# A change to a kernel

A Trainium2 kernel in raw Bass. Each change is traced through the code before it is run; then its result is given, and at the end why.

## The inputs

From the reference program:

~~~python
D_MODEL = 1024
BATCH = 1
SEQ = 256
DEPTH = 2
N_META = 16
N_A = DEPTH // 2
N_B = DEPTH - N_A
N_HEADS = 8
HEAD_DIM = D_MODEL // N_HEADS
D_FF = 2816
CONV_WIDTH = 3
BLOCK = 128
PAD = (-N_META) % BLOCK
LN_EPS = 1e-5
DEEPNORM_ALPHA = (2 * DEPTH) ** 0.25
DEEPNORM_BETA = (8 * DEPTH) ** -0.25
NEG_INF = -1e30
DEPTH_2 = 1
PAD_2 = BLOCK - N_META
EPS = 1e-6
NEG = -1e30
SSD_INNER = 2 * D_MODEL
SSD_HEADDIM = 64
SSD_HEADS = SSD_INNER // SSD_HEADDIM
SSD_GROUPS = 4
SSD_HPG = SSD_HEADS // SSD_GROUPS
SSD_STATE = 128
SSD_CONV = 4
SSD_XBC = SSD_INNER + 2 * SSD_GROUPS * SSD_STATE
ATT_HEADS = 16
ATT_KV_HEADS = 2
ATT_HEADDIM = 64
ATT_GQ = ATT_HEADS // ATT_KV_HEADS
WINDOW = 128
ATT_Q = ATT_HEADS * ATT_HEADDIM
ATT_KV = ATT_KV_HEADS * ATT_HEADDIM
REL_BUCKETS = 32
REL_MAX_DIST = 128
FFN_CONV = 3
N_BRANCH = 2
IN_WIDTHS = (SSD_INNER, SSD_XBC, SSD_HEADS, ATT_Q, ATT_KV, ATT_KV, D_MODEL, D_MODEL)
_drawn_inputs = setup_inputs
def setup_inputs(seed=0):
    out = dict(first_inputs(seed))
    for name, value in second_inputs(seed + 1).items():
        if name != "x":
            out[name + "_2"] = value
    return out
def setup_inputs(seed=0):
    import zlib
    import numpy as np
    out = dict(_drawn_inputs(seed))
    spreads = {}
    factors = {'ssd_conv_b_2': 7.92, 'attn_sinks_2': 8.0, 'gate_b_2': 2.719, 'ffn_conv_b_2': 8.0}
    for name, (base, spread) in spreads.items():
        noise = np.random.default_rng([zlib.crc32(name.encode()), seed]).standard_normal(out[name].shape)
        drawn = base * np.exp(spread * noise) if base else spread * noise
        out[name] = __import__('jax').numpy.asarray(drawn.astype(out[name].dtype))
    for name, factor in factors.items():
        out[name] = (out[name] * factor).astype(out[name].dtype)
    return out
~~~

## The kernel

This version passes the check below. Parts that the changes do not touch are left out, as marked.

~~~python
import math
from contextlib import ExitStack
import numpy as np
import concourse.bass as bass
from concourse import mybir
from concourse.alu_op_type import AluOpType as ALU
F32 = mybir.dt.float32
F32R = mybir.dt.float32r
ACT = mybir.ActivationFunctionType
AX = mybir.AxisListType
T = 272
NMETA = 16
# ... lines 13 to 24 left out
def constants():
    ident = np.eye(128, dtype=np.float32)
    causal = np.where(np.arange(128)[None, :] <= np.arange(128)[:, None], 0.0, NEG).astype(np.float32)
    cm = np.concatenate([np.zeros((128, 144), np.float32), causal], axis=1)
    tri = (np.arange(128)[None, :] >= np.arange(128)[:, None]).astype(np.float32)
# ... lines 30 to 37 left out
    both = np.concatenate([dm, db])
# ... lines 39 to 54 left out
        self.after = 0
class Plan:
    def __init__(self):
        self.units, self.groups, self.at = [], {}, {}
        self.rate, self.credit, self.pending = 2, 0.0, 0
# ... lines 60 to 62 left out
        self.bank = {}
    def queue(self, n):
        self.pending += n
# ... lines 66 to 121 left out
        G.after = self.advance(1)
# ... lines 123 to 134 left out
def woven(steps, also):
    for i, _ in enumerate(steps):
        also(i)
        yield
def idle(n):
    for _ in range(n):
        yield
def program(nc, A, out, scratch):
    ctx = ExitStack()
    with ctx:
        build(nc, A, out, scratch, ctx)
def build(nc, A, out, scratch, ctx):
    def sb(stack, name, shape, dt=F32):
        return stack.enter_context(nc.sbuf_tensor(name, shape, dt))
    def sem(name):
        return ctx.enter_context(nc.semaphore(name))
    NR, NH, LA = 6, 4, 3
    with ExitStack() as st:
# ... lines 153 to 155 left out
    H = sb(ctx, "H", [128, KD, T])
# ... lines 157 to 160 left out
    ident, identR = sb(ctx, "ident", [128, 128]), sb(ctx, "identR", [128, 128], F32R)
    mean1, mean5 = sb(ctx, "mean1", [128, 128]), sb(ctx, "mean5", [128, 128])
    cm, tri = sb(ctx, "cm", [128, T]), sb(ctx, "tri", [128, 432])
    RS, LNV, cc = sb(ctx, "RS", [128, T]), sb(ctx, "LNV", [128, T]), sb(ctx, "cc", [128, 4])
    PS = [ctx.enter_context(nc.psum_tensor(f"ps{i}", [128, 512], F32)) for i in range(8)]
    b1, cstk = ExitStack(), ExitStack()
    WF, FB, RB = sb(b1, "WF", [128, KD, 8]), sb(b1, "FB", [8, 1]), sb(b1, "RB", [32, 16])
    with ExitStack() as st:
        UL = sb(st, "UL", [128, KD, T], F32R)
    XC = sb(b1, "XC", [128, KD, T])
    prow = XC[:, 0:2, :].rearrange("p a c -> p (a c)")[:, 0:512].rearrange("p (a c) -> p a c", a=4)
    X0, X1, X2 = sb(cstk, "X0", [16, D]), sb(cstk, "X1", [128, D]), sb(cstk, "X2", [128, D])
    cstk.close()
# ... lines 174 to 179 stand in the diff
    def ffn_memory(f):
        with ExitStack() as st:
            HH.append(sb(st, f"HH{f}", [128, KF, T], F32R))
            HL.append(sb(st, f"HL{f}", [128, KF, T], F32R))
            SG.append([sb(st, f"SG{f}{i}", [128, 2, T]) for i in range(2)])
    ffn_memory(0)
    with ExitStack() as st:
# ... lines 187 to 190 left out
    fg = ExitStack()
# ... lines 192 to 199 left out
    XM, SMK = rf[0:16, 0:1024], rf[0:16, 1024:1024 + WS]
    HOT = SQ[0:32, :, :].rearrange("p a c -> p (a c)")[:, 0:WS]
    GC = CB[1][:, 256:256 + T]
    ffn_memory(2)
    class Softmax:
        def __init__(self, st, name):
            self.SS = [sb(st, f"{name}SS{i}", [128, 432]) for i in range(2)]
            self.P = [sb(st, f"{name}P{i}", [128, 432]) for i in range(3)]
            self.PT0, self.PT1, self.PT2 = (sb(st, f"{name}PT{i}", [128, n]) for i, n in enumerate((T, 256, 128)))
            self.MX, self.NM, self.SM, self.RC = ([sb(st, f"{name}{x}{i}", [128, 3]) for i in range(2)]
                                                  for x in ("MX", "NM", "SM", "RC"))
    with ExitStack() as st:
# ... lines 212 to 218 left out
    b2 = ExitStack()
    ma = ExitStack()
    GA = sb(ma, "GA", [128, KD, NV])
    with ExitStack() as st:
        ZS = sb(st, "ZS", [128, 16, NV])
# ... lines 224 to 235 stand in the diff
        B1, B0 = sb(st, "B1", [128, 16, 16]), sb(st, "B0", [16, 16, 16])
        QR = [sb(st, f"QR{i}", [128, T]) for i in range(8)]
        KZ = [[sb(st, f"KZ{p}{g}", [128, T]) for g in range(2)] for p in range(2)]
        VV, VN = sb(st, "VV", [128, T]), sb(st, "VN", [128, 3, 128])
        sw = Softmax(st, "sw")
    with ExitStack() as st:
        YB = sb(st, "YB", [128, 16, NV])
    YL = sb(ma, "YL", [128, 16, NV], F32R)
    with ExitStack() as st:
        BC = sb(st, "BC", [128, 8, T])
    with ExitStack() as st:
        GS = sb(st, "GS", [128, 8, T])[:, :, 0:NV]
        CBM = sb(st, "CBM", [128, 4, 432])
        CY = [sb(st, f"CY{i}", [128, 2, T]) for i in range(4)]
# ... lines 250 to 254 left out
    ma.close()
    NO = T - NMETA
    with ExitStack() as st:
        UT2 = sb(st, "UT2", [128, KD, T])
        FH, FL = sb(st, "FH", [128, KF, NO], F32R), sb(st, "FL", [128, KF, NO], F32R)
        OT, FN, SQF = sb(st, "OT", [128, 2, D]), sb(st, "FN", [128, 4, NO]), sb(st, "SQF", [128, 3, NO])
# ... lines 261 to 264 left out
    s_x, s_c, s_p, s_f, s_b, s_d, s_out = (sem(f"dma_{n}") for n in ("x", "c", "p", "f", "b", "d", "out"))
# ... lines 266 to 270 left out
    s_hx, s_h, s_hm, s_h2 = sem("hx"), sem("h"), sem("hm"), sem("h2")
# ... lines 272 to 277 left out
    s_qa = sem("qa")
# ... lines 279 to 286 left out
    s_oh, s_ol, s_ah, s_al = sem("oh"), sem("ol"), sem("ah"), sem("al")
    s_sq2, s_sum, s_ut = sem("sq2"), sem("sum"), sem("ut")
    s_kz0, s_kz = sem("kz0"), sem("kz")
    s_z2, s_gk, s_gg, s_zs, s_ga = sem("z2"), sem("gk"), sem("gg"), sem("zs"), sem("ga")
    s_dc, s_csz, s_sp2, s_dt, s_na, s_nega, s_cum2 = (sem(n) for n in ("dc", "csz", "sp2", "dt", "na", "nega", "cum2"))
    s_csh, s_csl, s_dT, s_dtt = sem("csh"), sem("csl"), sem("dT"), sem("dtt")
# ... lines 293 to 330 left out
    P = Plan()
# ... lines 332 to 334 left out
        P.ring = (0, 2, 4)
# ... lines 336 to 343 left out
        P.ring = (0, 2)
# ... lines 345 to 348 left out
        P.rate, P.credit = 4, 0.01
    def plan_root(i):
        assert P.pending in (10, 47, 19), P.pending
        P.run(("rs", i), 1)
        P.rate, P.credit = 3, 0.0
    P.credit = -6.0
    P.queue(12)
# ... lines 356 to 369 left out
    P.queue(34)
# ... lines 371 to 376 left out
    P.rate = 24
    plan_kv(0)
    P.drain("kv0")
    P.rate = 6
    for j in range(4):
# ... lines 382 to 386 left out
        P.queue(pipeline_steps(2 * j, 8) + pipeline_steps(2 * j + 1, 8))
    P.queue(sum(pipeline_steps(h, 8) for h in (8, 9, 10)))
    P.run("o", pipeline_steps(6, 8) + pipeline_steps(7, 8) + 1)
    P.rate = 16
    for j in range(4):
        P.group(("o", j), A["attn_w_o"][0], KD, 256 * j, 2, two(s_res, 32 + 2 * j),
                ((0, 6), (6, 2)) if j == 0 else None)
        P.rate = 2
# ... lines 395 to 416 stand in the diff
    P.drain("swa")
    P.queue(16)
    P.rate = 6
    for j in range(4):
        P.group(("ya", j), A["w_attn_branch_2"][0], KD, 256 * j, 2, two(s_ga, 2 * j))
    P.drain("ya")
    P.rate = 2
    for j in range(4):
        P.group(("bc", j), W_IN, KD, X_0 + 2048 + 256 * j, 2, two(s_ctap, 6 * j + 4), queue=1)
    P.queue(5)
    def ssd_steps(c):
        return 3 + (c > 1) + 2 * (c % 2 == 0 and c < 14) + (c > 5 and (c - 6) % 4 < 3)
    P.credit, P.rate, P.pool = -1.0, 8, (2,)
    for j in range(8):
        P.group(("xs", j), W_IN, KD, X_0 + 256 * j, 2, two(s_ctap, 6 * (4 + j) + 4))
        if j == 0:
            P.drain("cb")
            P.credit, P.rate = -4.0, 11.5
            P.queue(2)
        else:
            P.queue(ssd_steps(2 * j - 2) + ssd_steps(2 * j - 1))
    P.queue(ssd_steps(14) + ssd_steps(15) + 12)
    P.rate = 12
# ... lines 440 to 442 left out
    P.rate = 2
    for j in range(4):
        P.group(("ys", j), A["w_ssd_branch_2"][0], 16, 256 * j, 2, two(s_m1, 2 * j))
    for j in range(4):
        P.group(("out2", j), A["w_out_2"][0], KD, 256 * j, 2, two(s_h2, 2 * j), queue=1)
    P.drain("out2")
    P.ring, P.pool = (0, 2, 4), ()
# ... lines 450 to 452 left out
    P.ring, P.rate = (0, 2), 8
    for j in range(4):
        G = P.group(("fd", j), A["w_ffn_out_2"][0], KF, 256 * j, 2, two(s_h2, 8 + 2 * j), queue=4)
# ... lines 456 to 470 left out
    def src3(ps, n, sl=None):
        return ps.rearrange("p (a c) -> p a c", a=n)
# ... lines 473 to 482 left out
    def pe_norm(e, i, n0, more=0):
# ... lines 484 to 486 left out
        e.wait_ge(s_qa, 4 * (0, 1, 2, 2, 3)[i] + 4)
# ... lines 488 to 496 left out
    def pe_ln(e, i, n0, res):
# ... lines 498 to 500 left out
        for j in range(4):
            yield
            for k in (2 * j, 2 * j + 1):
                if k != 3 and k != 5 and k != 7:
                    e.wait_ge(s_sq, 5 * i + (1, 2, 3, 0, 4, 0, 5)[k])
                e.matmul(var, mean1[:], SQ[:, k % 4, n0:T], start=k == 0, stop=k == 7).then_inc(s_var, 1)
# ... lines 507 to 520 left out
    def pe_fa(e, h):
        if h < 8:
# ... lines 523 to 547 left out
            for t, (k0, k1) in enumerate(QT):
                tr = e.transpose(PS[6][0:k1 - k0, 128 * t:128 * t + 128], v[:, k0:k1], ident[:])
# ... lines 550 to 576 left out
    def pe_swa(e, h):
# ... lines 578 to 604 left out
        if 0 <= h - 2 < 16:
            if h > 2:
                e.wait_ge(s_p6, 16 + 2 * (h - 3) + 2)
            else:
                e.wait_ge(s_dtt, 5)
# ... lines 610 to 642 left out
    def pe_steps(e):
        for t in range(4):
# ... lines 645 to 650 left out
            e.transpose(PS[6][:, 0:n], prow[0:n, t, :], ident[0:n, 0:n]).then_inc(s_pt, 1)
# ... lines 652 to 656 left out
        for k in range(KD):
            if k == 0:
                e.wait_ge(s_f, 48)
            e.wait_ge(s_h, 16 + k + 1)
            mm = e.matmul(PS[6][0:8, 0:T], WF[:, k, :], H[:, k, :], start=k == 0, stop=k == KD - 1)
# ... lines 662 to 666 left out
        for i in (1, 2):
            q0, q1 = QT[i]
            tr = e.transpose(PS[6][0:q1 - q0, 8 * i:8 * i + 8], GC[0:8, q0:q1], ident[0:8, 0:8])
        tr.then_inc(s_gt, 1)
# ... lines 671 to 673 left out
        for k in range(KD):
            tr = e.transpose(PS[6][:, 16 * k:16 * k + 16], XM[:, k * 128:(k + 1) * 128], ident[0:16, 0:16])
        tr.then_inc(s_mt, 1)
# ... lines 677 to 679 left out
        e.matmul(PS[7][0:16, 0:MSTRIP], RB[:], HOT[:, STRIP:], start=True, stop=True).then_inc(s_st, 1)
        yield
        yield from pe_ln(e, 3, NMETA, True)
        for h in range(11):
# ... lines 684 to 709 stand in the diff
        for h in range(19):
            yield from pe_swa(e, h)
        yield from idle(16 + 4)
        for g in range(4):
# ... lines 714 to 723 left out
        for c in range(16):
# ... lines 725 to 735 left out
            for i, (t0, t1) in enumerate(ST):
                tr = e.transpose(PS[6][0:t1 - t0, 128 * i:128 * i + 128], x[:, t0:t1], ident[:])
            tr.then_inc(s_xt2, 1)
            yield
            yield from idle(c % 2 == 0 and c < 14)
            for h in (2 * c, 2 * c + 1):
                b, e_r = 4 + h % 2, identR[:, h:h + 1].to_broadcast([128, 128])
                if h < 2:
                    e.wait_ge(s_cbm, 8)
                    e.wait_ge(s_csh, 1)
                    e.wait_ge(s_csl, 1)
# ... lines 747 to 750 left out
                e.matmul(PS[b][:, 0:T], e_r, CSH[:, :], start=True, stop=False)
                e.matmul(PS[b][:, 0:T], e_r, CSL[:, :], start=False, stop=True).then_inc(s_eb, 1)
# ... lines 753 to 772 left out
        for k in range(KD):
# ... lines 774 to 776 left out
            for t in range(2):
                c0 = 256 * t + 128 * (k % 2)
                tr = e.transpose(PS[b][:, c0:c0 + 128], FN[:, i, 128 * t:128 * t + 128], ident[:])
            tr.then_inc(s_lt, 1)
            yield
    def pe_square_sum(e, SQ2, j, n0, base):
        e.wait_ge(s_sq2, base + j + 1)
# ... lines 784 to 899 left out
    def act_norm(e, i, n0, hi=None):
        t, r0 = col["ln_bias"]
        e.wait_ge(s_ls, 5 * i + 1)
        e.activation(XHW[:, :, T:T + 2], PV[:, t, r0 + 8 * i:r0 + 8 * i + 8].unsqueeze(2).to_broadcast([128, KD, 2]), ACT.Copy)
        for k in range(KD):
            e.wait_ge(s_cen, 5 * i + (1, 2, 3, 3, 4, 4, 5, 5)[k])
            e.activation(XH[:, k, n0:T], XC[:, k, n0:T], ACT.Copy, scale=pc("ln_gain", 8 * i + k)).then_inc(s_xh, 1)
        yield
        for j in range(4):
            w = 1 if j == 0 else 2
            for k in range(2 * j, 2 * j + 2, w):
                e.activation(R[:, k:k + w, n0:T], XC[:, k:k + w, n0:T], ACT.Square).then_inc(s_sq, 1)
# ... lines 912 to 918 left out
        for k in range(KD):
            e.wait_ge(s_scl, 8 * i + k + 1)
            e.activation(H[:, k, n0:T], XC[:, k, n0:T], ACT.Identity, scale=pc("ln_gain", 8 * i + k),
                         bias=pc("ln_bias", 8 * i + k)).then_inc(s_h, 1)
            yield
        if hi is not None:
            for k in range(KD):
                e.activation(hi[:, k, n0:T], XC[:, k, n0:T], ACT.Identity, scale=pc("ln_gain", 8 * i + k),
# ... lines 927 to 929 left out
    def act_norm5(e):
        n0 = NMETA
        e.preload_act_table_set("natural_log_exp_and_others")
        for j in range(4):
            w = 1 if j == 0 else 2
            for k in range(2 * j, 2 * j + 2, w):
                e.wait_ge(s_cen, 25 + (1, 2, 3, 3, 4, 4, 5, 5)[k])
                e.activation(R[:, k:k + w, n0:T], XC[:, k:k + w, n0:T], ACT.Square).then_inc(s_sq, 1)
        e.wait_ge(s_var, var_done[5])
        act_rstd(e, PS[6][:, n0:T], 3, T - n0, 5)
        for k in range(KD):
# ... lines 941 to 956 stand in the diff
    def act_mix_high(e, i):
        if 0 < i <= KD:
            e.wait_ge(s_ut, i)
            e.activation(XH[:, i - 1, :], SQ[:, (i - 1) % 4, :], ACT.Copy).then_inc(s_xh, 1)
    def act_ln(e, i, hi, n0):
        e.preload_act_table_set("natural_log_exp_and_others")
        yield
        for j in range(4):
            w = 1 if j == 0 else 2
            for n, k in enumerate(range(2 * j, 2 * j + 2, w)):
# ... lines 967 to 972 left out
                e.activation(SQ[:, q, n0:T], XC[:, s, n0:T], ACT.Square).then_inc(s_sq, 1)
# ... lines 974 to 979 left out
        if hi is not None:
            for k in range(KD):
                e.wait_ge(s_scl, 8 * i + k + 1)
                e.activation(hi[:, k, n0:T], XC[:, k, n0:T], ACT.Identity, scale=pc("ln_gain", 8 * i + k),
                             bias=pc("ln_bias", 8 * i + k)).then_inc(s_xh, 1)
                yield
        for k in range(KD):
            e.wait_ge(s_scl, 8 * i + k + 1)
            e.activation(H[:, k, n0:T], XC[:, k, n0:T], ACT.Identity, scale=pc("ln_gain", 8 * i + k),
                         bias=pc("ln_bias", 8 * i + k)).then_inc(s_h, 1)
            yield
    def act_rstd(e, psum, eps, n, call):
        e.activation(LNV[:, 0:n], psum, ACT.Ln, bias=cc[:, eps:eps + 1]).then_inc(s_lnv, 1)
        e.wait_ge(s_lnv, call + 1)
        e.activation(RS[:, 0:n], LNV[:, 0:n], ACT.Exp, scale=-0.5).then_inc(s_rs, 1)
    def act_softplus(e, z, n, tmp, s):
# ... lines 996 to 999 left out
        e.activation(tmp, tmp, ACT.Exp, scale=-1.0).then_inc(s, 1)
# ... lines 1001 to 1011 left out
    def act_fa(e, h):
        if h < 8:
# ... lines 1014 to 1018 left out
            e.activation(VM[h % 4][0:16, 0, :], PS[6][0:16, 0:128], ACT.Copy).then_inc(s_vm, 1)
            e.activation(VM[h % 4][:, 1:3, :], src3(PS[6][:, 128:384], 2), ACT.Copy).then_inc(s_vm, 1)
            yield
        if 0 <= h - 3 < 8:
            g = h - 3
            e.wait_ge(s_av, g + 1)
            e.activation(OH[:, g, 16:T], PS[7][:, 16:T], ACT.Copy).then_inc(s_oh, 1)
# ... lines 1026 to 1028 left out
        if 0 <= h - 2 < 8:
# ... lines 1030 to 1033 left out
            e.activation(fa.PT0[0:16, 16:272], PS[6][0:16, 16:272], ACT.Copy).then_inc(s_p6, 1)
            e.activation(fa.PT2[:], PS[6][:, 272:400], ACT.Copy).then_inc(s_p6, 1)
# ... lines 1036 to 1047 left out
    def act_swa(e, h):
# ... lines 1049 to 1075 left out
        if 0 <= h - 2 < 16:
            g = h - 2
            e.wait_ge(s_t7, 8 + g + 1)
            e.activation(sw.PT1[:], PS[7][:, 0:256], ACT.Copy).then_inc(s_p7, 1)
            yield
    def act_square_sum(e, SQ2, j, n0, base):
# ... lines 1082 to 1084 left out
        e.activation(SQ2[:, q, 0:T - n0], H[:, 2 * j:2 * j + 2, n0:T], ACT.Square).then_inc(s_sq2, 1)
    def act_conv_end(e, q):
        dst = [BC[:, 2 * q + m, :] for m in range(2)] if q < 4 else [CY[(q - 4) % 4][:, m, :] for m in range(2)]
        if q > 1:
            e.wait_ge(s_cz, 2 * (q - 2) + 2)
        for m in range(2):
            e.wait_ge(s_ctap, 6 * q + 4 + m + 1)
            e.activation(TH[q % 2][:, m, :], dst[m], ACT.Tanh, scale=0.5).then_inc(s_th, 1)
    def act_gn(e, g, step):
        if step == 0:
# ... lines 1095 to 1097 left out
            e.activation(SY[:], YB[:, 4 * g:4 * g + 4, :], ACT.Square).then_inc(s_gsq, 1)
        if step == 2:
            e.wait_ge(s_gsum, g + 1)
            e.activation(VS[:, g, :], PS[6][:, 0:NV], ACT.Copy).then_inc(s_vs, 1)
    def act_gn_root(e, g0, g1):
# ... lines 1103 to 1105 left out
        e.activation(VS[:, g0:g1, :], VS[:, g0:g1, :], ACT.Exp, scale=-0.5).then_inc(s_gr, 1)
    def act_gn_high(e, g):
        e.wait_ge(s_gn, g + 1)
        for k in range(4 * g, 4 * g + 4):
            e.activation(YH[:, k, :], YB[:, k, :], ACT.Copy, scale=pc("ssd_norm_w_2", k)).then_inc(s_yh, 1)
    def act_steps(e):
        for t in range(4):
            n = nrow[t]
            e.wait_ge(s_pt, t + 1)
            e.activation(PV[:, t, 0:n], PS[6][:, 0:n], ACT.Copy).then_inc(s_par, 1)
# ... lines 1116 to 1130 left out
        e.activation(NCF[:], GC, ACT.Copy, scale=-1.0).then_inc(s_nc, 1)
        yield
        e.wait_ge(s_nc, 1)
        e.activation(NCH[:], NCF[:], ACT.Copy).then_inc(s_nch, 1)
        yield
        e.wait_ge(s_gt, 1)
        e.activation(CTT[:, 1:3, :], src3(PS[6][:, 8:24], 2), ACT.Copy).then_inc(s_ctt, 1)
# ... lines 1138 to 1157 left out
        yield
        yield from act_heads(e)
    def act_dt(e):
        e.wait_ge(s_vt, 9)
        e.activation(VN[0:16, 0, :], PS[6][0:16, 0:128], ACT.Copy).then_inc(s_vm, 1)
# ... lines 1163 to 1180 stand in the diff
        e.activation(EX2[:], EX2[:], ACT.Relu, scale=-1.0).then_inc(s_r2, 1)
        e.wait_ge(s_r2, 1)
        e.activation(EX2[:], EX2[:], ACT.Exp, scale=-1.0).then_inc(s_x2, 1)
        yield
    def act_heads(e):
        for c in range(16):
# ... lines 1187 to 1198 left out
            e.activation(E[:, 0:272], PS[5][:, 0:T], ACT.Relu, scale=-1.0, bias=PCT[:, 0, h:h + 1])
            e.activation(E[:, 272:416], PS[5][:, 128:T], ACT.Relu, scale=-1.0, bias=PCT[:, 1, h:h + 1]).then_inc(s_er, 1)
# ... lines 1201 to 1203 left out
            e.activation(E[:], E[:], ACT.Exp, scale=-1.0).then_inc(s_ee, 1)
# ... lines 1205 to 1235 left out
        for k in range(KD):
# ... lines 1237 to 1240 left out
            e.activation(SQF[:, i, :], H[:, k, NMETA:T], ACT.Square).then_inc(s_lsq, 1)
# ... lines 1242 to 1244 left out
            e.activation(FN[:, k % 4, :], H[:, k, NMETA:T], ACT.Copy, scale=pc("norm_final_w_2", k)).then_inc(s_fn, 1)
            yield
    def high(e, u, q):
# ... lines 1248 to 1253 left out
        e.activation(wh[u.n % NH][:, c], raw[u.n % NR][:, c], ACT.Copy).then_inc(s_hi, 1)
# ... lines 1255 to 1264 left out
    def scalar(e):
# ... lines 1266 to 1269 left out
        def take(name, dst, s, m, scale=1.0):
# ... lines 1271 to 1397 left out
        for a in range(2):
            pp = slice(64 * a, 64 * a + 64)
            e.activation(DC[pp, :], DC2[pp, :].rearrange("p (c a) -> p c a", a=2)[:, :, a], ACT.Copy,
                         scale=0.5).then_inc(s_dc, 1)
# ... lines 1402 to 1456 left out
        for k in range(KD):
            e.wait_ge(s_ut, 8 + k + 1)
            e.activation(XH[:, k, TS:T], UT2[:, k, 0:NV], ACT.Copy, scale=pc("norm_ffn_w_2", k)).then_inc(s_xh, 1)
        for j in range(11):
# ... lines 1461 to 1468 left out
            for m in range(2):
                e.wait_ge(s_fm, 2 * j + m + 1)
                e.activation(FH[:, 2 * j + m, :], UP[j % 2][:, m, :], ACT.Copy).then_inc(s_hh, 1)
# ... lines 1472 to 1480 left out
        e.activation(RS[:, 0:2], LNV[:, 0:2], ACT.Exp, scale=-0.5).then_inc(s_rs, 1)
        e.wait_ge(s_rs, 9)
        for b in (1, 3):
            e.wait_ge(s_lt, 2 * b + 2)
            for t in range(2):
                e.activation(OT[:, t, 256 * b:256 * b + 256], PS[4 + b][:, 256 * t:256 * t + 256], ACT.Copy,
                             scale=RS[:, t:t + 1]).then_inc(s_oa, 1)
    def dve_norm(e, i, n0, lo=None):
        t, r0 = col["ln_bias"]
        e.wait_ge(s_mu, i + 1)
        for j in range(4):
            w = 1 if j == 0 else 2
            for k in range(2 * j, 2 * j + 2, w):
                e.tensor_tensor(XC[:, k:k + w, n0:T], R[:, k:k + w, n0:T],
                                PS[7][:, n0:T].unsqueeze(1).to_broadcast([128, w, T - n0]),
                                ALU.subtract).then_inc(s_cen, 1)
        for k in range(KD):
            e.wait_ge(s_xh, (8, 16, 24, 40, 48)[i] + k + 1)
            if k == 0:
                e.tensor_tensor(XLW[:, :, T:T + 2],
                                PV[:, t, r0 + 8 * i:r0 + 8 * i + 8].unsqueeze(2).to_broadcast([128, KD, 2]),
                                XHW[:, :, T:T + 2].bitcast(F32), ALU.subtract)
            e.scalar_tensor_tensor(out=XL[:, k, n0:T], in0=XC[:, k, n0:T], scalar=pc("ln_gain", 8 * i + k),
                                   in1=XH[:, k, n0:T].bitcast(F32), op0=ALU.mult, op1=ALU.subtract).then_inc(s_xl, 1)
# ... lines 1505 to 1513 left out
        if lo is not None:
            yield
            for k in range(KD):
                e.wait_ge(s_xh, 32 + k + 1)
                e.tensor_tensor(lo[:, k, n0:T], H[:, k, n0:T], KXH[:, k, n0:T].bitcast(F32),
                                ALU.subtract).then_inc(s_xl, 1)
                yield
    def dve_square_sum(e, q, n0, s, count, base):
        for n in range(1, 4):
            e.wait_ge(s, count + 2 + n)
            if n > 1:
                e.wait_ge(s_qa, base + n - 1)
            e.tensor_tensor(q[:, 0:2, n0:T], q[:, 0:2, n0:T], q[:, 2 * n:2 * n + 2, n0:T], ALU.add).then_inc(s_qa, 1)
        e.wait_ge(s_qa, base + 3)
        e.tensor_tensor(q[:, 0, n0:T], q[:, 0, n0:T], q[:, 1, n0:T], ALU.add).then_inc(s_qa, 1)
    def dve_norm5(e):
# ... lines 1530 to 1533 left out
        e.tensor_tensor(UH[:, :, 0:n0], H[:, :, 0:n0], PV[:, 0, w:w + 8].unsqueeze(2).to_broadcast([128, KD, n0]), ALU.mult)
        e.wait_ge(s_mu, 6)
        for j in range(4):
            v = 1 if j == 0 else 2
            for k in range(2 * j, 2 * j + 2, v):
                e.tensor_tensor(XC[:, k:k + v, n0:T], R[:, k:k + v, n0:T],
                                PS[7][:, n0:T].unsqueeze(1).to_broadcast([128, v, T - n0]),
                                ALU.subtract).then_inc(s_cen, 1)
        for b in (KZ[0][0], KZ[0][1], KZ[1][0], KZ[1][1], VN):
            e.memset(b[:], 0.0)
# ... lines 1544 to 1551 stand in the diff
            e.tensor_tensor(XC[:, k, n0:T], XC[:, k, n0:T], RS[:, 0:T - n0], ALU.mult).then_inc(s_scl, 1)
        for k in range(KD):
            e.wait_ge(s_scl, 40 + k + 1)
            e.tensor_scalar(H[:, k, n0:T], XC[:, k, n0:T], pc("ln_gain", 40 + k), pc("ln_bias", 40 + k), ALU.mult,
                            ALU.add).then_inc(s_h, 1)
        for k in range(KD):
            e.wait_ge(s_xh, 56 + k + 1)
# ... lines 1559 to 1578 stand in the diff
                e.wait_ge(s_xl, 64 + i - 3)
            e.scalar_tensor_tensor(out=SQ[:, i % 4, :], in0=H[:, i, :], scalar=pc("norm_mix_w_2", i), in1=RS[:],
                                   op0=ALU.mult, op1=ALU.mult).then_inc(s_ut, 1)
        if 2 <= i < KD + 2:
            e.wait_ge(s_xh, 64 + i - 1)
            e.tensor_tensor(XL[:, i - 2, :], SQ[:, (i - 2) % 4, :], XH[:, i - 2, :].bitcast(F32),
                            ALU.subtract).then_inc(s_xl, 1)
    def dve_ln(e, i, hi, lo, n0):
        mean = PS[7][:, n0:T]
        yield
        for j in range(4):
            w = 1 if j == 0 else 2
            for k in range(2 * j, 2 * j + 2, w):
# ... lines 1592 to 1594 left out
                e.tensor_tensor(XC[:, s, n0:T], R[:, s, n0:T], mean.unsqueeze(1).to_broadcast([128, w, T - n0]),
                                ALU.subtract).then_inc(s_cen, 1)
# ... lines 1597 to 1607 left out
        for k in range(KD):
            if hi is not None:
                e.wait_ge(s_h, 8 * i + k + 1)
                e.tensor_tensor(lo[:, k, n0:T], H[:, k, n0:T], hi[:, k, n0:T].bitcast(F32),
                                ALU.subtract).then_inc(s_xl, 1)
            yield
    def dve_cumsum(e, bufs, n, s):
        for i in range(9):
            a, b, sh = bufs[i % 2], bufs[1 - i % 2], 1 << i
            e.wait_ge(s, i + 1)
            e.tensor_tensor(b[0:n, 256:256 + T], a[0:n, 256:256 + T], a[0:n, 256 - sh:256 - sh + T],
                            ALU.add).then_inc(s, 1)
            yield
    def dve_reduce(e, sm, h, n0, tiles, sink=None):
        i, ready = h % 2, {2: s_s2, 1: s_s1, 0: s_s0}
        for n, q in enumerate(tiles):
# ... lines 1624 to 1631 left out
    def dve_fa(e, h):
        if h < 8:
            i = h % 2
            e.wait_ge(s_sc2, h + 1)
            if h == 0:
                e.wait_ge(s_ctt, 1)
                e.wait_ge(s_c, 32)
            if h > 1:
                e.wait_ge(s_ex, 2 * (h - 2) + 2)
            e.scalar_tensor_tensor(out=fa.SS[i][:, 0:272], in0=PS[4][:, 0:T], scalar=CTT[:, 2, h:h + 1], in1=cm[:],
                                   op0=ALU.add, op1=ALU.add).then_inc(s_s2, 1)
            e.wait_ge(s_sc1, h + 1)
            e.scalar_tensor_tensor(out=fa.SS[i][:, 272:416], in0=PS[5][:, 0:144], scalar=CTT[:, 1, h:h + 1],
                                   in1=cm[:, 128:272], op0=ALU.add, op1=ALU.add).then_inc(s_s1, 1)
            yield
        if 0 <= h - 3 < 8:
            g = h - 3
            e.wait_ge(s_oh, g + 1)
            e.tensor_tensor(OL[:, g, 16:T], PS[7][:, 16:T], OH[:, g, 16:T].bitcast(F32), ALU.subtract).then_inc(s_ol, 1)
# ... lines 1651 to 1665 left out
    def dve_swa(e, h):
        if h < 16:
# ... lines 1668 to 1673 left out
            e.tensor_tensor(SS[:, 0:272], PS[4][:, 0:T], B2[:, h, ::-1], ALU.add).then_inc(s_s2, 1)
            e.wait_ge(s_sc1, 8 + h + 1)
            e.tensor_tensor(SS[:, 272:288], PS[5][:, 0:16], B1[:, h, ::-1], ALU.add)
            e.tensor_tensor(SS[:, 288:416], PS[5][:, 16:144], B2[:, h, 127::-1], ALU.add).then_inc(s_s1, 1)
            e.tensor_tensor(SS[0:16, 416:432], PS[5][0:16, 144:160], B0[:, h, ::-1], ALU.add).then_inc(s_s0, 1)
            yield
        if 0 <= h - 3 < 16:
# ... lines 1681 to 1683 left out
            e.tensor_tensor(AL[pp, g // 2, :], PS[7][pp, TS:T], AH[pp, g // 2, :].bitcast(F32),
                            ALU.subtract).then_inc(s_al, 1)
            yield
        if 0 <= h - 1 < 16:
# ... lines 1688 to 1690 left out
            e.tensor_tensor(sw.SM[i][:], sw.SM[i][:], sw.MX[i][:], ALU.add).then_inc(s_sm, 1)
# ... lines 1692 to 1704 left out
    def dve_steps(e):
# ... lines 1706 to 1714 left out
        e.scalar_tensor_tensor(out=CB[0][0:8, 256:256 + T], in0=Z8, scalar=0.0, in1=L8, op0=ALU.min,
                               op1=ALU.subtract).then_inc(s_cum, 1)
        yield
        yield from dve_cumsum(e, CB, 8, s_cum)
        yield
        e.wait_ge(s_nch, 1)
        e.tensor_tensor(NCL[:], NCF[:], NCH[:].bitcast(F32), ALU.subtract).then_inc(s_ncl, 1)
# ... lines 1722 to 1724 left out
        e.tensor_copy(H[:, :, 0:16], src3(PS[6][:, 0:128], KD)).then_inc(s_hm, 1)
# ... lines 1726 to 1728 left out
        e.tensor_tensor(SMK[:, 0:STRIP], SMK[:, 0:STRIP], PS[6][0:16, 0:STRIP], ALU.add)
        e.tensor_tensor(SMK[:, STRIP:], SMK[:, STRIP:], PS[7][0:16, 0:MSTRIP], ALU.add).then_inc(s_smk, 1)
        yield
        yield from dve_ln(e, 3, XH, XL, NMETA)
        for h in range(11):
# ... lines 1734 to 1765 stand in the diff
        e.tensor_tensor(EX2[:].rearrange("p (h t) -> p h t", h=32), PS[7][0:16, :].rearrange("p (h t) -> p h t", h=32),
                        NCT[0:16, 2, :].unsqueeze(2).to_broadcast([16, 32, 16]), ALU.add).then_inc(s_d2, 1)
        yield
        yield
    def dve_heads(e):
# ... lines 1771 to 1774 left out
        for g in range(4):
            b = 4 + g % 2
            e.wait_ge(s_cb1, g + 1)
            e.scalar_tensor_tensor(out=CBM[:, g, 0:416], in0=PS[b][:, 0:416], scalar=0.25, in1=tri[:, 0:416],
                                   op0=ALU.mult, op1=ALU.mult).then_inc(s_cbm, 1)
            e.scalar_tensor_tensor(out=CBM[0:16, g, 416:432], in0=PS[7][0:16, 0:16], scalar=0.25,
                                   in1=tri[0:16, 416:432], op0=ALU.mult, op1=ALU.mult).then_inc(s_cbm, 1)
# ... lines 1782 to 1786 left out
        for c in range(16):
# ... lines 1788 to 1791 left out
            if c == 0:
                e.wait_ge(s_dtt, 4)
# ... lines 1794 to 1796 left out
            e.tensor_tensor(o, PS[6][:, 0:256].rearrange("p (t h d) -> p t h d", t=2, h=2),
                            DTT[:, 0:2, 2 * c:2 * c + 2].unsqueeze(3).to_broadcast([128, 2, 2, 64]), ALU.mult)
            e.tensor_tensor(XDT[c % 2][0:16, 2, :].rearrange("p (h d) -> p h d", h=2),
                            PS[6][0:16, 256:384].rearrange("p (h d) -> p h d", h=2),
                            DTT[0:16, 2, 2 * c:2 * c + 2].unsqueeze(2).to_broadcast([16, 2, 64]),
# ... lines 1802 to 1809 left out
            e.tensor_scalar(E[:, 0:272], PS[4][:, 0:T], NCT[:, 0, h:h + 1], 0.0, ALU.add, ALU.min)
            e.tensor_scalar(E[:, 272:416], PS[4][:, 128:T], NCT[:, 1, h:h + 1], 0.0, ALU.add, ALU.min).then_inc(s_e, 1)
# ... lines 1812 to 1844 left out
    def dve_conv_end(e, q):
        dst = [BC[:, 2 * q + m, :] for m in range(2)] if q < 4 else [CY[(q - 4) % 4][:, m, :] for m in range(2)]
# ... lines 1847 to 1850 left out
    def dve_gn_add(e, g):
        e.wait_ge(s_gsq, g + 1)
        e.tensor_tensor(SY[:, 0:2, :], SY[:, 0:2, :], SY[:, 2:4, :], ALU.add).then_inc(s_gadd, 1)
# ... lines 1854 to 1876 left out
    def vector(e):
# ... lines 1878 to 2113 left out
        for j in range(4):
# ... lines 2115 to 2120 left out
            for m in range(2):
                k = 2 * j + m
                e.wait_ge(s_m1, k + 1)
                e.tensor_tensor(GS[:, k, :], GS[:, k, :], GA[:, k, :], ALU.add).then_inc(s_m2, 1)
                e.wait_ge(s_xh, 72 + k + 1)
                e.tensor_tensor(XL[:, k, TS:T], GS[:, k, :], XH[:, k, TS:T].bitcast(F32),
                                ALU.subtract).then_inc(s_xl, 1)
            side.run(G.after)
        def add_h(G, j, n0):
            for m in range(2):
                k = 2 * j + m
                e.wait_ge(s_acc, G.acc + m + 1)
                e.tensor_tensor(H[:, k, n0:T], H[:, k, n0:T], PS[G.b0 + m][:, 0:T - n0], ALU.add).then_inc(s_h2, 1)
# ... lines 2134 to 2138 left out
        for j in range(11):
# ... lines 2140 to 2146 left out
            for m in range(2):
                k = 2 * j + m
                e.wait_ge(s_hh, 88 + k + 1)
                e.tensor_tensor(FL[:, k, :], UP[s][:, m, :], FH[:, k, :].bitcast(F32), ALU.subtract).then_inc(s_hl, 1)
# ... lines 2151 to 2160 left out
    def pool_steps(e):
        yield from idle(4)
        for c in range(KD):
            e.wait_ge(s_xl, c + 1)
            e.tensor_tensor(H[:, c, :], XH[:, c, :].bitcast(F32), XL[:, c, :].bitcast(F32), ALU.add).then_inc(s_hx, 1)
# ... lines 2166 to 2170 left out
        yield
        yield from idle(34)
        for h in range(11):
            yield from idle((h < 8) + (0 <= h - 3 < 8))
            if 0 <= h - 1 < 8:
# ... lines 2176 to 2182 stand in the diff
                pool_normalise(e, sw, h - 1, 8, (2, 1, 0))
                yield
            yield from idle(2 * (0 <= h - 2 < 16) + (h < 16))
        yield from idle(16 + 4 + 4)
        e.wait_ge(s_cbm, 8)
        e.wait_ge(s_x2, 1)
        e.tensor_tensor(EX2[:].rearrange("p (g h t) -> p g h t", g=4, h=8), EX2[:].rearrange("p (g h t) -> p g h t", g=4, h=8),
                        CBM[0:16, :, 416:432].unsqueeze(2).to_broadcast([16, 4, 8, 16]), ALU.mult).then_inc(s_m2x, 1)
# ... lines 2191 to 2212 left out
        for k in range(KD):
            if 0 < k < 6:
# ... lines 2215 to 2218 left out
                e.tensor_tensor(SQF[:, 0, :], SQF[:, 0, :], SQF[:, i, :], ALU.add).then_inc(s_lacc, 1)
# ... lines 2220 to 2232 left out
    def low_pool(e, u, q):
        where, count = u.lo[q]
        if where == "pool":
            c = slice(q * u.step * u.ncol, min(u.g, (q + 1) * u.step) * u.ncol)
            e.wait_ge(s_hi, u.hi[q])
            e.tensor_tensor(wl[u.n % NR][:, c], raw[u.n % NR][:, c], wh[u.n % NH][:, c].bitcast(F32),
                            ALU.subtract).then_inc(s_lop, 1)
    def pool(e):
# ... lines 2241 to 2254 left out
        e.dma_start(cm[:], A["c_cm"]).then_inc(s_c, 16)
        e.dma_start(tri[:], A["c_tri"]).then_inc(s_c, 16)
# ... lines 2257 to 2292 left out
        e.wait_ge(s_res, 48)
        e.wait_ge(s_b, 64)
        sk, sv = A["attn_sinks_2"], scratch
        def shifted(off, nq, n):
# ... lines 2297 to 2303 stand in the diff
        e.dma_start(B2[:, :, 256:272], shifted(STRIP + 271 - 144, 128, 16)).then_inc(s_b, 16)
        e.dma_start(B1[:], shifted(STRIP + 271 - 16, 128, 16)).then_inc(s_b, 16)
        e.dma_start(B0[:], shifted(STRIP + 271, 16, 16)).then_inc(s_b, 16)
        group("kv2")
# ... lines 2308 to 2339 left out
    def sync(e):
        e.dma_start(ident[:], A["c_ident"]).then_inc(s_x, 16)
# ... lines 2342 to 2368 left out
    A = {n[3:]: nc.dram_tensor(n, a.shape, mybir.dt.from_np(a.dtype), kind="ExternalInput").ap()
         for n, a in arrays.items()}
# ... lines 2371 to 2375 left out
~~~

## The check

Each version is built for the chip and then run in the instruction-level simulator with its race detector on. The run must end, and the outputs must be finite and agree with the reference within bounds. A version can fail by a data race, a semaphore race, a deadlock, NaN or inf, wrong values, a read of memory that it has not written, or a refusal by the build. The simulator fills memory that was never written with NaN and refuses most reads of bytes that still belong to an earlier tile.

## Change 1, to the kernel above

~~~diff
--- before.py
+++ after.py
@@ -174,6 +174,8 @@
     with ExitStack() as st:
         UH = sb(st, "UH", [128, KD, T], F32R)
     R, SQ = sb(b1, "R", [128, KD, T]), sb(b1, "SQ", [128, 4, T])
+    with ExitStack() as st:
+        SQB = sb(st, "SQB", [128, 2, T])
     KXH, KXL = sb(b1, "KXH", [128, KD, T], F32R), sb(b1, "KXL", [128, KD, T], F32R)
     T2 = [SQ[:, 3, :], R[:, 7, :]]
     HH, HL, SG = [], [], []
@@ -224,12 +226,12 @@
     YH = sb(ma, "YH", [128, 16, NV], F32R)
     CSH, CSL = sb(ma, "CSH", [128, T], F32R), sb(ma, "CSL", [128, T], F32R)
     DTT, NCT, PCT = (sb(ma, n, [128, 3, 32]) for n in ("DTT", "NCT", "PCT"))
-    DTB, AN, DC, DC2 = sb(ma, "DTB", [32, 1]), sb(ma, "AN", [32, 1]), sb(ma, "DC", [128, 16]), sb(ma, "DC2", [128, 32])
+    DTB, AN, DC, DC2 = sb(ma, "DTB", [32, 1]), sb(ma, "AN", [128, 32]), sb(ma, "DC", [128, 16]), sb(ma, "DC2", [128, 32])
     EX2 = sb(ma, "E16", [16, 512])
     with ExitStack() as st:
         ZD, LD, BD = sb(st, "ZD", [32, T]), sb(st, "LD", [32, T]), sb(st, "BD", [32, 512])
-        CSB = [sb(st, f"CSB{i}", [128, 256 + T]) for i in range(2)]
-    DC_ = CSB[1][:, 256:256 + T]
+        DTA = sb(st, "DTA", [128, 3, 128])
+    CST, DCP = PS[6][:, 96:192], PS[6][:, 192:192 + T]
     with ExitStack() as st:
         AH, AL = sb(st, "AH", [128, KD, NV], F32R), sb(st, "AL", [128, KD, NV], F32R)
         SNK, B2 = sb(st, "SNK", [128, 16]), sb(st, "B2", [128, 16, 272])
@@ -395,22 +397,23 @@
     plan_norm(4)
     P.bank[4], P.bank[5] = (s_s2, 8), (s_s1, 8)
     plan_ffn(3, A["ffn2_wg"][1], A["ffn2_wu"][1], A["ffn2_wd"][1])
-    P.queue(1 + 7)
+    P.queue(1)
     P.run("ln5", 1)
-    P.rate, P.credit = 4, 0.01
     P.group("kv2", W_IN, KD, K0, 2, two(s_cr, 24))
     P.group("dt", W_IN, KD, DT0, 1, [(s_cr, 27)])
+    P.queue(1)
     P.drain("rs6")
-    P.queue(20)
-    P.rate, P.credit = 6, 0.0
+    P.queue(12)
+    P.rate, P.credit = 3.5, 0.0
     for j in range(4):
         P.group(("q2", j), W_IN, KD, Q0 + 256 * j, 2, two(s_cr, 27 + 2 * j))
     P.drain("q2")
     P.ring = (0, 2)
     swa_free = P.bank[4], P.bank[5]
     P.queue(sum(pipeline_steps(h, 16) for h in range(19)))
-    P.rate, P.pool = 9, (1, 3)
+    P.rate = 9
     for j in range(8):
+        P.pool = (1, 3) if j > 2 else ()
         P.group(("z", j), W_IN, KD, Z0 + 256 * j, 2, two(s_z2, 2 * j))
     for j in range(4):
         P.group(("ga", j), W_IN, KD, GA0 + 256 * j, 2, two(s_gk, 2 * j))
@@ -684,26 +687,36 @@
             yield from pe_fa(e, h)
         yield from pe_norm(e, 4, NMETA)
         yield from pe_norm5(e)
-        yield from idle(5)
         e.wait_ge(s_qa, 20)
         e.matmul(PS[6][:, 0:T], mean1[:], SQ[:, 0, 0:T], start=True, stop=True).then_inc(s_sum, 1)
-        yield
         yield
         e.wait_ge(s_cr, 26)
         for t, (k0, k1) in enumerate(QT):
             tr = e.transpose(PS[6][0:k1 - k0, 128 * t:128 * t + 128], VV[:, k0:k1], ident[:])
         tr.then_inc(s_vt, 1)
         yield
-        yield from idle(3 + 3 + 9 + 1)
+        yield from idle(4)
         e.wait_ge(s_dt, 1)
-        e.wait_ge(s_cum2, 10)
         e.wait_ge(s_vm, 18)
         for i, (t0, t1) in enumerate(ST):
-            e.transpose(PS[6][0:t1 - t0, 32 * i:32 * i + 32], ZD[:, t0:t1], ident[0:32, 0:32])
-            tr = e.transpose(PS[6][0:t1 - t0, 96 + 32 * i:128 + 32 * i], DC_[0:32, t0:t1], ident[0:32, 0:32])
+            tr = e.transpose(PS[6][0:t1 - t0, 32 * i:32 * i + 32], ZD[:, t0:t1], ident[0:32, 0:32])
         tr.then_inc(s_dT, 1)
+        yield
+        yield
+        e.wait_ge(s_cum2, 2)
+        e.wait_ge(s_c, 32)
+        e.matmul(CST[:, 0:32], tri[:, 0:128], DTA[:, 0, 0:32], start=True, stop=True)
+        e.matmul(CST[:, 32:64], tri[:, 128:256], DTA[:, 0, 0:32], start=True, stop=False)
+        e.matmul(CST[:, 32:64], tri[:, 272:400], DTA[:, 1, 0:32], start=False, stop=True)
+        e.matmul(CST[0:16, 64:96], tri[:, 256:272], DTA[:, 0, 0:32], start=True, stop=False)
+        e.matmul(CST[0:16, 64:96], tri[:, 400:416], DTA[:, 1, 0:32], start=False, stop=False)
+        e.matmul(CST[0:16, 64:96], tri[0:16, 416:432], DTA[0:16, 2, 0:32], start=False, stop=True)
+        e.matmul(DCP[:, 0:T], DTA[:, 0, :], tri[:, 0:T], start=True, stop=False)
+        e.matmul(DCP[:, 128:T], DTA[:, 1, :], tri[:, 272:416], start=False, stop=False)
+        e.matmul(DCP[:, 256:T], DTA[0:16, 2, :], tri[0:16, 416:432], start=False, stop=True).then_inc(s_dT, 1)
+        yield
+        yield
         e.wait_ge(s_bd, 1)
-        e.wait_ge(s_c, 32)
         e.matmul(PS[7][0:16, :], tri[0:32, 128:144], BD[:], start=True, stop=True).then_inc(s_b2, 1)
         yield
         yield from idle(2)
@@ -941,16 +954,13 @@
             e.wait_ge(s_scl, 40 + k + 1)
             e.activation(UH[:, k, n0:T], XC[:, k, n0:T], ACT.Identity, scale=GW[:, k:k + 1],
                          bias=GW[:, 8 + k:9 + k]).then_inc(s_xh, 1)
+        for j, q in enumerate((SQ[:, 0:2, :], SQ[:, 2:4, :], SQB[:], SQ[:, 2:4, :])):
+            e.wait_ge(s_h, 40 + 2 * j + 2)
+            if j == 3:
+                e.wait_ge(s_qa, 17)
+            e.activation(q, H[:, 2 * j:2 * j + 2, :], ACT.Square).then_inc(s_sq2, 1)
         yield
     def act_mix_sum(e):
-        for j in range(4):
-            e.wait_ge(s_h, 40 + 2 * j + 2)
-            if j > 1:
-                e.wait_ge(s_qa, 16 + j - 1)
-            q = 2 * min(j, 1)
-            e.activation(SQ[:, q:q + 2, :], H[:, 2 * j:2 * j + 2, :], ACT.Square).then_inc(s_sq2, 1)
-            yield
-        yield from idle(2)
         e.wait_ge(s_sum, 1)
         act_rstd(e, PS[6][:, 0:T], 1, T, 6)
         yield
@@ -1163,18 +1173,20 @@
         e.activation(VN[:, 1:3, :], src3(PS[6][:, 128:384], 2), ACT.Copy).then_inc(s_vm, 1)
         yield
         yield from act_softplus(e, ZD[:], 32, LD[:], s_sp2)
-        yield
         e.activation(AN[:], AN[:], ACT.Exp).then_inc(s_na, 1)
         yield
-        yield from idle(1 + 9)
-        e.wait_ge(s_cum2, 10)
-        e.activation(CSH[:], DC_, ACT.Copy).then_inc(s_csh, 1)
         yield
         e.wait_ge(s_dT, 1)
-        for o, dst, sc in ((0, DTT, 0.5), (96, NCT, -1.0)):
-            e.activation(dst[:, 0:2, :], src3(PS[6][:, o:o + 64], 2), ACT.Copy, scale=sc).then_inc(s_dtt, 1)
-            e.activation(dst[0:16, 2, :], PS[6][0:16, o + 64:o + 96], ACT.Copy, scale=sc).then_inc(s_dtt, 1)
-        e.activation(PCT[:, 0:2, :], src3(PS[6][:, 96:160], 2), ACT.Copy).then_inc(s_dtt, 1)
+        e.activation(DTT[:, 0:2, :], src3(PS[6][:, 0:64], 2), ACT.Copy, scale=0.5).then_inc(s_dtt, 1)
+        e.activation(DTT[0:16, 2, :], PS[6][0:16, 64:96], ACT.Copy, scale=0.5).then_inc(s_dtt, 1)
+        yield
+        yield
+        e.wait_ge(s_dT, 2)
+        e.activation(CSH[:], DCP, ACT.Copy).then_inc(s_csh, 1)
+        e.activation(NCT[:, 0:2, :], src3(CST[:, 0:64], 2), ACT.Copy, scale=-1.0).then_inc(s_dtt, 1)
+        e.activation(NCT[0:16, 2, :], CST[0:16, 64:96], ACT.Copy, scale=-1.0).then_inc(s_dtt, 1)
+        e.activation(PCT[:, 0:2, :], src3(CST[:, 0:64], 2), ACT.Copy).then_inc(s_dtt, 1)
+        yield
         yield
         yield
         e.wait_ge(s_d2, 1)
@@ -1544,8 +1556,7 @@
         for b in sw.MX + sw.SM:
             e.memset(b[:], 0.0)
         e.memset(sw.PT0[:], 0.0).then_inc(s_kz0, 1)
-        for b in CSB:
-            e.memset(b[:], 0.0).then_inc(s_csz, 1)
+        e.memset(DTA[:], 0.0).then_inc(s_csz, 1)
         e.wait_ge(s_rs, 6)
         for k in range(KD):
             e.wait_ge(s_cen, 25 + (1, 2, 3, 3, 4, 4, 5, 5)[k])
@@ -1559,20 +1570,14 @@
             e.wait_ge(s_h, 40 + k + 1)
             e.scalar_tensor_tensor(out=UL[:, k, :], in0=H[:, k, :], scalar=pc("norm_mix_w_2", k),
                                    in1=UH[:, k, :].bitcast(F32), op0=ALU.mult, op1=ALU.subtract).then_inc(s_xl, 1)
-        yield
-    def dve_mix_sum(e):
-        yield from idle(2)
-        for j in range(1, 4):
-            e.wait_ge(s_sq2, j + 1)
-            if j > 1:
-                e.wait_ge(s_qa, 16 + j - 1)
-            e.tensor_tensor(SQ[:, 0:2, :], SQ[:, 0:2, :], SQ[:, 2:4, :], ALU.add).then_inc(s_qa, 1)
-            if j < 3:
-                yield
+        for n, q in enumerate((SQ[:, 2:4, :], SQB[:], SQ[:, 2:4, :])):
+            e.wait_ge(s_sq2, n + 2)
+            if n:
+                e.wait_ge(s_qa, 16 + n)
+            e.tensor_tensor(SQ[:, 0:2, :], SQ[:, 0:2, :], q, ALU.add).then_inc(s_qa, 1)
         e.wait_ge(s_qa, 19)
         e.tensor_tensor(SQ[:, 0, :], SQ[:, 0, :], SQ[:, 1, :], ALU.add).then_inc(s_qa, 1)
         yield
-        yield from idle(2)
     def dve_mix_chunk(e, i):
         if i < KD:
             if i > 3:
@@ -1734,32 +1739,33 @@
             yield from dve_fa(e, h)
         yield from dve_norm(e, 4, NMETA)
         yield from dve_norm5(e)
-        yield from dve_mix_sum(e)
+        yield
         yield from woven(dve_dt(e), lambda i: dve_mix_chunk(e, i))
         for h in range(19):
             yield from dve_swa(e, h)
         yield from dve_heads(e)
     def dve_dt(e):
-        yield
-        yield from idle(3)
+        yield from idle(4)
         e.wait_ge(s_sp2, 4)
         e.scalar_tensor_tensor(out=ZD[:], in0=ZD[:], scalar=0.0, in1=LD[:], op0=ALU.max, op1=ALU.add).then_inc(s_dt, 1)
-        yield
         e.wait_ge(s_na, 1)
         e.tensor_scalar(AN[:], AN[:], -1.0, None, ALU.mult).then_inc(s_nega, 1)
         yield
-        e.wait_ge(s_dt, 1)
+        yield
+        e.wait_ge(s_dT, 1)
         e.wait_ge(s_nega, 1)
-        e.wait_ge(s_csz, 2)
-        e.tensor_scalar(CSB[0][0:32, 256:256 + T], ZD[:], AN[:, 0:1], None, ALU.mult).then_inc(s_cum2, 1)
-        yield
-        yield from dve_cumsum(e, CSB, 32, s_cum2)
-        e.wait_ge(s_cum2, 10)
-        e.tensor_tensor(BD[:].rearrange("p (h t) -> p h t", h=32), DC_[0:32, 256:T].unsqueeze(1).to_broadcast([32, 32, 16]),
+        e.wait_ge(s_csz, 1)
+        e.tensor_tensor(DTA[:, 0:2, 0:32], src3(PS[6][:, 0:64], 2), AN[:].unsqueeze(1).to_broadcast([128, 2, 32]),
+                        ALU.mult).then_inc(s_cum2, 1)
+        e.tensor_tensor(DTA[0:16, 2, 0:32], PS[6][0:16, 64:96], AN[0:16, :], ALU.mult).then_inc(s_cum2, 1)
+        yield
+        yield
+        e.wait_ge(s_dT, 2)
+        e.tensor_tensor(BD[:].rearrange("p (h t) -> p h t", h=32), DCP[0:32, 256:T].unsqueeze(1).to_broadcast([32, 32, 16]),
                         ident[0:32, 0:32].unsqueeze(2).to_broadcast([32, 32, 16]), ALU.mult).then_inc(s_bd, 1)
+        yield
         e.wait_ge(s_csh, 1)
-        e.tensor_tensor(CSL[:], DC_, CSH[:].bitcast(F32), ALU.subtract).then_inc(s_csl, 1)
-        yield
+        e.tensor_tensor(CSL[:], DCP, CSH[:].bitcast(F32), ALU.subtract).then_inc(s_csl, 1)
         yield
         e.wait_ge(s_b2, 1)
         e.wait_ge(s_dtt, 4)
@@ -2176,7 +2182,7 @@
                 pool_normalise(e, fa, h - 1, 0, (2, 1))
                 yield
             yield from idle(2 * (0 <= h - 2 < 8) + (h < 8))
-        yield from idle(19 + 1 + 7 + 20)
+        yield from idle(19 + 1 + 1 + 12)
         for h in range(19):
             yield from idle((h < 16) + (0 <= h - 3 < 16))
             if 0 <= h - 1 < 16:
@@ -2297,7 +2303,8 @@
             return bass.AP(tensor=sv.tensor, offset=sv.offset + WS - n - off, ap=[[1, nq], [WS, 16], [1, n]])
         dd = A["ssd_d_2"]
         e.dma_start(DTB[:], A["ssd_dt_bias_2"].rearrange("l p -> p l")).then_inc(s_d, 16)
-        e.dma_start(AN[:], A["ssd_a_log_2"].rearrange("l p -> p l")).then_inc(s_d, 16)
+        al = A["ssd_a_log_2"]
+        e.dma_start(AN[:], bass.AP(tensor=al.tensor, offset=al.offset, ap=[[0, 128], [1, 32]])).then_inc(s_d, 16)
         e.dma_start(DC2[:], bass.AP(tensor=dd.tensor, offset=dd.offset, ap=[[0, 128], [1, 32]])).then_inc(s_d, 16)
         e.dma_start(SNK[:], bass.AP(tensor=sk.tensor, offset=sk.offset, ap=[[0, 128], [1, 16]])).then_inc(s_b, 16)
         e.dma_start(B2[:, :, 0:256], shifted(127, 128, 256)).then_inc(s_b, 16)
~~~

### Trace

1. The hunks in order.
 - `SQB` [128,2,T] is a closed temporary in front of `KXH`, so it shares KXH's first bytes.
 - `AN` becomes [128,32]; the two `CSB` buffers give way to `DTA` [128,3,128]. `CST` and `DCP` are views of PS[6], columns 96:192 and 192:464.
 - Plan: queue 1+7 becomes 1 and 1; 20 becomes 12; rates change; `P.pool` is empty for z groups 0 to 2.
 - PE: the s_sum matmul moves earlier, ZD transposes alone give s_dT 1, and nine matmuls give s_dT 2.
 - ACT: the squares move into `act_norm5`; DTT is read after s_dT 1; CSH, NCT and PCT after s_dT 2.
 - DVE: one DTA memset (s_csz 1), square sums in `dve_norm5`, and DTA products (s_cum2 1, 2) instead of the scan.
 - Pool idle becomes 19+1+1+12. The AN DMA becomes a broadcast.

2. Do the square sums close without a cycle? ACT writes SQ[0:2], SQ[2:4] and SQB at s_h 42, 44, 46, then SQ[2:4] again at s_h 48 and `e.wait_ge(s_qa, 17)`. DVE produces all of s_h 41..48 before its UL loop, and that loop waits for those and for s_xh 57..64, which ACT posts before the squares. DVE then adds at s_sq2 2 (qa 17), s_sq2 3 with qa 17 (qa 18), s_sq2 4 with qa 18 (qa 19), and the last add gives qa 20. PE waits for qa 20. The rewrite of SQ[2:4] follows its reader by qa 17. Closed.

3. Does SQB hit live KXH data? The printed KXH reader is `dve_norm` with `lo`, at s_xh 33..40. The square of chunk 2 waits for s_h 46, far later in DVE's stream. The printed reader is dead by then; the matmuls reading KXH are left out, but they belong to the earlier attention layer.

4. Do the step counts agree with the plan? After ln5 the mix sum takes one step: PE one yield after the s_sum matmul, ACT one after `act_rstd`, DVE the bare `yield`. For the 12: PE has vt 1, idle 4, then 2, 2, 1, and `idle(2)`, total 12. DVE has idle 4, then 2, 2, 1, 1, and 2 after EX2, total 12. ACT has 9 plus the yields of `act_softplus`; the old list gave 17 plus the same for 20, so softplus has 3, and 9+3 = 12. Pool idles 1+1+12 after its 19. All agree.

5. Does the shorter `dve_dt` cut `dve_mix_chunk` short? The chunk needs i from 0 to KD+1 = 9. `woven` now gives i = 0..11. All eight XL chunks are made.

6. Can the dt chain deadlock? By step: DVE 4 makes ZD and negates AN; PE 5 transposes; ACT 6 makes DTT and DVE 6 makes DTA; PE 7 multiplies; ACT 8 makes CSH, NCT, PCT and DVE 8 makes BD; DVE 9 makes CSL; PE 9 makes b2; DVE 10 makes EX2; ACT 11 waits for s_d2. Each wait looks to an earlier slot, or to one in the same slot with no return edge. DVE 4 waits for s_na, which ACT 4 posts after its own softplus. No cycle in the printed lines. The planner's interleaved groups are left out.

7. Are the sums right? The uses in CBM place tile 0 at tri 0:272, tile 1 at 272:416 and tile 2 at 416:432. CST[:,0:32] takes tri 0:128. CST[:,32:64] takes 128:256 with DTA 0, and 272:400 with DTA 1. CST[0:16,64:96] takes 256:272, 400:416 and 416:432. DCP is the same sum transposed. DTA columns 32:128 are zero by `e.memset(DTA[:], 0.0)`, so DCP rows 32..127 are zero, as DC_ was. The product uses the unscaled transpose; the 0.5 stays on DTT only.

8. Do `start` flags lose a sum? The Trainium skill's PSUM page says first_mm clears bits for the whole bank in the written quadrants, not data. The groups here run one after another: each `start=True` follows the previous group's last matmul. In DCP the first matmul sets the bits of columns 0:272, so the parts at 128:T and 256:T add. DTT's columns 0:96 keep their data. Closed.

9. Are the operands legal? Each new DVE operation that reads PS[6] has one PSUM input and one SBUF input. Matmul operands are fp32 in SBUF, with K = 128 or 16 from partition 0 and N at most 272. PS[6] use ends at column 464 of 512. DTA is 1,536 bytes per partition where two CSB took 4,224; AN grows slightly. The AN broadcast repeats the source only.

10. Semaphore totals: s_dtt is 2 + 2 + 1 = 5, with NCT at 4 as EX2 requires, and `pe_swa` still waits for 5. s_csz is 1 and its waiter asks 1. s_dT is 1 then 2. s_d keeps its number of DMAs. EX2's own read stays behind s_dtt 4.

11. Is PS[6] reused too soon? `pe_swa` at h = 2 waits for s_dtt 5, which covers ACT's reads. DVE's last read, CSL, comes before `dve_swa` 0 on DVE, and the transposed probabilities descend from s_s2 and s_sm posted by later DVE operations. DVE is a strict FIFO by the skill's TensorE page, with a pipe drain between operations. No conflicting write is found.

12. Is PS[6] shared by two engines at once? After s_dT 1, ACT reads columns 0:96 and so does DVE; after s_dT 2, ACT copies DCP while DVE forms BD. PE's matmuls into columns 96:464 wait for s_cum2 2, not for s_dtt 2, so ACT's DTT reads of the same bank are not ordered against them by a printed wait. The bytes are disjoint, or both accesses are reads, so no value is at stake in memory order. The PSUM page nevertheless calls such overlap a collision, reads against reads included. ACT's two copies take roughly as long as DVE's two products, and PE has an idle slot and group matmuls between. This does not close; whether the check counts it cannot be settled from the printed lines.

13. Does the vt transpose overwrite PS[6] before `act_rstd` reads the sum? PE waits for s_cr 26, the kv2 results. Those takes are left out. `plan` drains rs6 after queuing kv2, and the wait is unchanged.

14. Weighing: sums, counts, flags, lifetimes and step order hold. The riskiest new access is the nine matmuls into PS[6]; the DTA bytes they read are closed by `e.wait_ge(s_cum2, 2)`, while the bank overlap with ACT stays open and is the one route to a failure, as B. The forecast is a narrow pass.

Verdict before the run: it passes the check (chance of passing: 57 in 100).

### Result

The version failed with a data race.

~~~text
PsumBankConflict: PSUM bank conflict (core 0): DVE READ(ps6) and the earlier Activation READ(ps6) both use PSUM bank 6, partitions 0-31, and nothing orders them: the earlier instruction is Activation instruction #1153 and engine DVE is only synchronized with Activation instructions through #1150.
Prior Instruction I-2889 : ACT Activation out=[dt.float32@DTT_set+64:[[96, 16], [1, 32]]] in=[dt.float32@ps6_set+64:[[512, 16], [1, 32]], 0, 0.5, 0] func=ActivationFunctionType.Copy  update:S[dtt]++1
Current Instruction I-7345 : DVE TensorTensor wait:S[csz]>=1 out=[dt.float32@DTA_set:[[384, 128], [128, 2], [1, 32]]] in=[dt.float32@ps6_set:[[512, 128], [1, 64]], dt.float32@AN_set:[[32, 128], [0, 2], [1, 32]]] op=AluOpType.mult  update:S[cum2]++1
~~~

## Trying a fix

Step 12 found it: Activation #1153 is the DTT copy posting `s_dtt` 2, and DVE I-7345 is the first DTA product. DVE needs `s_dtt` 2 before DTA, which also orders PE through `s_cum2`. The same slip at BD needs `s_dtt` 5 after `s_dT` 2.

~~~diff
--- before.py
+++ after.py
@@ -1754,4 +1754,5 @@
         yield
         e.wait_ge(s_dT, 1)
+        e.wait_ge(s_dtt, 2)
         e.wait_ge(s_nega, 1)
         e.wait_ge(s_csz, 1)
@@ -1762,4 +1763,5 @@
         yield
         e.wait_ge(s_dT, 2)
+        e.wait_ge(s_dtt, 5)
         e.tensor_tensor(BD[:].rearrange("p (h t) -> p h t", h=32), DCP[0:32, 256:T].unsqueeze(1).to_broadcast([32, 32, 16]),
                         ident[0:32, 0:32].unsqueeze(2).to_broadcast([32, 32, 16]), ALU.mult).then_inc(s_bd, 1)
~~~

ACT, DVE, PE, ACT, DVE now take bank 6 in turn: DTT at 2, DTA, the nine matmuls, PCT at 5, then BD and CSL. ACT's copies wait only for `s_dT`, so neither new wait closes a cycle in the printed lines, and no count changes. The risks are left-out group work between the same slots, and the first `pe_swa` write to bank 6 after CSL, which likely descends from later DVE work. Chance of passing: 84 in 100.

The patched version passed the check.

The wait for `s_dtt` 2 orders the reported pair, and with both waits in place no further fault shows under the check; the patched version was not run on a chip. The patch cures the fault. It gives up the overlap of ACT's and DVE's reads of PS[6] and keeps the rest of the change. The `BD` wait was not tested alone, and the order of the first `pe_swa` write after `CSL` rests on left-out lines. The printed lines show no other place to mend.

## Why change 1 failed

What decides is bank and 32-partition quadrant, not bytes: two engines need an order between them even when both only read. The Trainium skill's PSUM page states this: overlapping ScalarE and VectorE reads of one bank and quadrant raised `PSUM_COLLISION` on 20 of 20 executes and mostly returned wrong data. A chip would be harmed where the two reads overlap.

Before the change DVE formed its product from `ZD` and took the sums from `DC_`, both in SBUF, and of the printed lines in this stage only ACT read the transposes in PS[6].

The trace in hindsight. Step 12 found the shared bank and left it open, and the forecast was still a pass. It wrote "no value is at stake in memory order", yet by the page it cites colliding reads mostly return wrong data. It also wrote that "whether the check counts it cannot be settled"; the run shows that the check reports such a pair as a data race. Comparing the lengths of the copies and products was no ordering. The two identical `e.wait_ge(s_dT, 1)` lines, with no `s_dtt` wait before DVE's product, showed the fault before the run. Step 14 called the nine matmuls the riskiest new access, but the pair that failed was two reads.

Step 11 asked only about a later write, and the patched version keeps that reuse and passes. Step 6's same-slot pairs, ACT 6 with DVE 6 and ACT 8 with DVE 8, were examined for a deadlock, and sharing a slot orders nothing. Step 12's further pairs, PE against the `DTT` copies and `BD` against ACT after `s_dT` 2, had no ordering wait in the printed lines either; the patched version orders both through `s_dtt`.

To carry over. When a change moves an operand from SBUF into a PSUM bank that another engine also reads or writes, check that waits, directly or through another engine, order every two accesses by different engines to that bank and quadrant, two reads included; a shared producer count orders neither consumer against the other.
